# A change to a kernel

A Trainium2 kernel in raw Bass. Each change is traced through the code before it is run; then its result is given, and at the end why.

## The inputs

From the reference program:

~~~python
D_MODEL = 1024
BATCH = 1
SEQ = 512
DEPTH = 1
DEC_BATCH = 8
DEC_SEQ = 16
PAST_LEN = 128
CHUNK = 64
Q_BLOCK = 128
N_MIXERS = 2
SB_HEADS = 16
SB_HEAD_DIM = D_MODEL // SB_HEADS
RW_HEAD_DIM = 64
RW_HEADS = D_MODEL // RW_HEAD_DIM
DECAY_LORA = 64
AAA_LORA = 64
GATE_LORA = 160
N_EXPERTS = 16
N_GROUPS = 4
EXPERTS_PER_GROUP = N_EXPERTS // N_GROUPS
TOP_K = 2
D_EXPERT = 512
NORM_EPS = 1e-6
LNX_EPS = 64e-5
kernel_name = 'hybrid_stickbreak_rwkv7_grouped_moe_stream_step'
_drawn_inputs = setup_inputs
def setup_inputs(seed: int = 0) -> dict:
    key = jax.random.key(seed)
    ks = iter(jax.random.split(key, 48))
    f32 = jnp.float32
    nrm = lambda shape, scale: jax.random.normal(next(ks), shape, f32) * scale
    D = D_MODEL
    return {
        'x_prompt': nrm((BATCH, SEQ, D), 1.0),
        'x_sample': nrm((DEC_BATCH, DEC_SEQ, D), 1.0),
        'cache_sb_k': nrm((DEC_BATCH, PAST_LEN, SB_HEADS, SB_HEAD_DIM), 1.0),
        'cache_sb_v': nrm((DEC_BATCH, PAST_LEN, SB_HEADS, SB_HEAD_DIM), 1.0),
        'state_rw_wkv': nrm((DEC_BATCH, RW_HEADS, RW_HEAD_DIM, RW_HEAD_DIM), 0.5),
        'state_rw_shift': nrm((DEC_BATCH, 1, D), 1.0),
        'c_prompt': nrm((BATCH, D), 1.0),
        'c_sample': nrm((DEC_BATCH, D), 1.0),
        'ada_w': nrm((DEPTH, D, 6 * D), 0.5 * D ** -0.5),
        'ada_b': nrm((DEPTH, 6 * D), 0.02),
        'norm_mix_g': 1.0 + nrm((DEPTH, D), 0.02),
        'norm_ffn_g': 1.0 + nrm((DEPTH, D), 0.02),
        'final_norm_g': 1.0 + nrm((D,), 0.02),
        'sb_w_qkv': nrm((D, 3 * D), D ** -0.5),
        'sb_w_o': nrm((D, D), D ** -0.5),
        'rw_mu': jax.random.uniform(next(ks), (6, D), f32, 0.0, 1.0),
        'rw_w_r': nrm((D, D), D ** -0.5),
        'rw_w_k': nrm((D, D), D ** -0.5),
        'rw_w_v': nrm((D, D), D ** -0.5),
        'rw_w0': jax.random.uniform(next(ks), (D,), f32, -5.0, 0.0),
        'rw_w1': nrm((D, DECAY_LORA), D ** -0.5),
        'rw_w2': nrm((DECAY_LORA, D), 0.5 * DECAY_LORA ** -0.5),
        'rw_a0': nrm((D,), 0.3),
        'rw_a1': nrm((D, AAA_LORA), D ** -0.5),
        'rw_a2': nrm((AAA_LORA, D), 0.5 * AAA_LORA ** -0.5),
        'rw_g1': nrm((D, GATE_LORA), D ** -0.5),
        'rw_g2': nrm((GATE_LORA, D), GATE_LORA ** -0.5),
        'rw_k_k': 0.85 + nrm((D,), 0.02),
        'rw_k_a': 1.0 + nrm((D,), 0.02),
        'rw_r_k': nrm((RW_HEADS, RW_HEAD_DIM), 0.1),
        'rw_lnx_g': 1.0 + nrm((D,), 0.02),
        'rw_lnx_b': nrm((D,), 0.02),
        'rw_w_o': nrm((D, D), D ** -0.5),
        'router_w': nrm((D, N_EXPERTS), D ** -0.5),
        'router_bias': nrm((N_EXPERTS,), 0.01),
        'exp_w_gate': nrm((DEPTH, N_EXPERTS, D, D_EXPERT), D ** -0.5),
        'exp_w_up': nrm((DEPTH, N_EXPERTS, D, D_EXPERT), D ** -0.5),
        'exp_w_down': nrm((DEPTH, N_EXPERTS, D_EXPERT, D), D_EXPERT ** -0.5),
    }
def setup_inputs(seed=0):
    import zlib
    import numpy as np
    out = dict(_drawn_inputs(seed))
    spreads = {}
    factors = {'norm_mix_g': 3.01, 'final_norm_g': 2.883}
    for name, (base, spread) in spreads.items():
        noise = np.random.default_rng([zlib.crc32(name.encode()), seed]).standard_normal(out[name].shape)
        drawn = base * np.exp(spread * noise) if base else spread * noise
        out[name] = __import__('jax').numpy.asarray(drawn.astype(out[name].dtype))
    for name, factor in factors.items():
        out[name] = (out[name] * factor).astype(out[name].dtype)
    return out
~~~

## The kernel

This version passes the check below. Parts that the changes do not touch are left out, as marked.

~~~python
from contextlib import ExitStack
import concourse.bass as bass
from concourse import mybir
F32 = mybir.dt.float32
I32 = mybir.dt.int32
BF16 = mybir.dt.bfloat16
F32R = mybir.dt.float32r
ALU = mybir.AluOpType
ACT = mybir.ActivationFunctionType
AX_X = mybir.AxisListType.X
P = 128
D = 1024
KD = D // P
SEQ = 512
NS = 8
SS = 16
NSAM = NS * SS
PAST = 128
TOK = SEQ + NSAM
NT = TOK // P
NTP = SEQ // P
NC = 1 + NS
H = 16
HD = 64
NPAIR = H // 2
CW = 32
NG4 = P // CW
ADW = 512
BIAS_ROW = CW - 1
NE = 16
NGRP = 4
EPG = NE // NGRP
FE = 512
KF = FE // P
EPS = 1e-6
SCALE = HD ** -0.5
def stream_step(nc, io):
    with ExitStack() as ctx:
        build(nc, io, ctx)
def build(nc, io, ctx):
    def sb(name, shape, dt=F32, c=ctx):
        return c.enter_context(nc.sbuf_tensor(name, shape, dt))
    def next_place():
        return -(-nc.sbuf_base // 32) * 32
    def sem(name):
        return ctx.enter_context(nc.semaphore(name))
    x_tok = sb("x_tok", [P, NT, D])
    h_T_at = next_place()
    h_T = sb("h_T", [P, KD, TOK])
    ident = sb("ident", [P, P])
    sum_sel = sb("sum_sel", [P, NC])
    sel_tok_at = next_place()
# ... lines 53 to 99 left out
    ZC = 6 * 512
    ZH = ZC // 2
    SELF = 2048 + 256
    PAST_AT = SELF + P
# ... lines 104 to 122 left out
    MAX_SLOTS = NE + 2 * TOK // P - 1
# ... lines 124 to 155 left out
    TAB_E, TAB_N = 0, MAX_SLOTS + 1
    TAB_F = TAB_N + 1
    TAB_G = TAB_F + MAX_SLOTS + 1
    TAB_W = TAB_G + MAX_SLOTS + 1
    TAB_L = TAB_W + MAX_SLOTS + 1
    TAB = TAB_L + 1
# ... lines 162 to 171 left out
    phase_r.close()
    x_slot = sb("x_slot", [P, D])
    x_slotT_hi = sb("x_slotT_hi", [P, KD, P], F32R)
    x_slotT_lo = sb("x_slotT_lo", [P, KD, P], F32R)
    sig = sb("sig", [P, FE])
    hid = sb("hid", [P, FE])
    hidT = sb("hidT", [P, KF, P])
    y_slot = sb("y_slot", [P, D])
    RING = 4
    UK = KD // RING
# ... lines 182 to 187 left out
    ZIN = -(-(MAX_SLOTS + 1) // (NPAIR - 1))
    ZOUT = -(-(MAX_SLOTS - NE - 1) // (NPAIR - 1))
    slots_in = nc.dram_tensor("slots_in", [ZIN * (NPAIR - 1) * P, D], F32, kind="Internal").ap()
    slots_out = nc.dram_tensor("slots_out", [(NE + 1 + ZOUT * (NPAIR - 1)) * P, D], F32, kind="Internal").ap()
    slots_in_z = slots_in.rearrange("(p n) (a c) -> p (n a) c", p=P, a=2)
    slots_out_z = slots_out[NE * P:, :].rearrange("(p n) (a c) -> p (n a) c", p=P, a=2)
    def zero_rows(n):
        return zeros[:, :].unsqueeze(1).to_broadcast([P, 2 * n, D // 2])
    z = ctx.enter_context(nc.psum_tensor("z", [P, ZC], F32))
    fill_ps = ctx.enter_context(nc.psum_tensor("fill_ps", [P, 2, 512], F32))
    def zb(b, a=0, e=512):
        return z[:, 512 * b + a:512 * b + e]
    def blocks_of(buf, first, step, n):
        lo = first - first % step
        return buf[:, lo:lo + step * n].rearrange("p (n c) -> p n c", c=step)[:, :, first % step:first % step + P]
    def two_of(buf, first, step):
        return bass.AP(tensor=buf, offset=first, ap=[[ZC, P], [step, 2], [1, P]])
# ... lines 205 to 271 left out
    y_slot_stored = sem("y_slot_stored")
    zeros_stored = sem("zeros_stored")
    consts_b = sem("consts_b")
    scattered = sem("scattered")
    gathered = [sem(f"gathered{t}") for t in range(NT)]
    bias_loaded = sem("bias_loaded")
    rows_mm = sem("rows_mm")
    rows_kept = sem("rows_kept")
    rows_kept_act = sem("rows_kept_act")
    rows_hi_ready = sem("rows_hi_ready")
    rows_lo_ready = sem("rows_lo_ready")
    o_hi_ready = sem("o_hi_ready")
    o_lo_ready = sem("o_lo_ready")
    wo_hi_ready = sem("wo_hi_ready")
    wo_lo_ready = sem("wo_lo_ready")
    wo_used = sem("wo_used")
    proj_ready = sem("proj_ready")
    proj_kept = sem("proj_kept")
    proj_added = sem("proj_added")
    std2_ready = sem("std2_ready")
    std3_ready = sem("std3_ready")
    h2_ready = sem("h2_ready")
    h2T_mm = sem("h2T_mm")
    h2T_kept = sem("h2T_kept")
    route_mm = sem("route_mm")
    route_kept = sem("route_kept")
    logits_ready = sem("logits_ready")
    sig_exp = sem("sig_exp")
    route_step = sem("route_step")
    chosen_ready = sem("chosen_ready")
    places_mm = sem("places_mm")
    rows_known = sem("rows_known")
    slots_known = sem("slots_known")
    hi_ready = sem("hi_ready")
    table_set = sem("table_set")
    lo_ready = sem("lo_ready")
    unit_used = sem("unit_used")
    x_hi_ready = sem("x_hi_ready")
    x_slotT_mm = sem("x_slotT_mm")
    x_slotT_kept = sem("x_slotT_kept")
    gate_sig = sem("gate_sig")
    sig_step = sem("sig_step")
    hid_ready = sem("hid_ready")
    hidT_mm = sem("hidT_mm")
    hidT_kept = sem("hidT_kept")
    down_ready = sem("down_ready")
    y_slot_kept = sem("y_slot_kept")
    first_gathered = sem("first_gathered")
    mixed = sem("mixed")
    mix_kept = sem("mix_kept")
    x2_ready = sem("x2_ready")
    x2_last_ready = sem("x2_last_ready")
    y_ready = sem("y_ready")
    def phase_b_sync(sp):
        sp.wait_ge(ada_kept, 4 + NPAIR)
        sp.dma_start(mod_rows[BIAS_ROW:BIAS_ROW + 1, :, :].rearrange("p a n -> p (a n)"),
                     io["ada_b"][0:1, 2 * D:6 * D]).then_inc(bias_loaded, 16)
        sp.wait_ge(o_ready, NPAIR)
        sp.wait_ge(kv_stored, 64 * NPAIR)
        sp.dma_start(g_ffn[:, :], io["norm_ffn_g"].to_broadcast([P, D])).then_inc(rows_loaded, 16)
        sp.wait_ge(consts_b, 12)
        sp.dma_start(router_w[:, :, 0:NE], io["router_w"].rearrange("(k p) e -> p k e", p=P)).then_inc(rows_loaded, 16)
        sp.dma_start(router_b[:, :], io["router_bias"].unsqueeze(0).to_broadcast([P, NE])).then_inc(rows_loaded, 16)
        sp.wait_ge(proj_ready, 2 * NT)
        sp.wait_ge(rows_mm, 8)
        for i in range(2):
            load_expert(sp, i, 0, 0, None)
        sp.wait_ge(scattered, 16 * 2 * NT)
        sp.dma_start(x_slot[:, :], slots_in[0:P, :]).then_inc(x_slot_loaded, 16)
        load_expert(sp, 2, 0, 0, None)
        for i in range(2):
            sp.wait_ge(exp_loaded[i], 16)
            load_expert(sp, i, 1, 1, None)
        sp.wait_ge(x_slotT_mm, 1)
        sp.dma_start(x_slot[:, :], slots_in[P:2 * P, :]).then_inc(x_slot_loaded, 16)
        sp.wait_ge(exp_loaded[2], 16)
        load_expert(sp, 2, 1, 1, None)
        sp.wait_ge(slots_known, 1)
        n = sp.value_load(slot_tab[0:1, TAB_N:TAB_N + 1], min_val=NE, max_val=MAX_SLOTS)
        with sp.Fori(0, n) as j:
            after = sp.value_load(slot_tab[0:1, bass.ds(j + TAB_F, 1)], min_val=2, max_val=NE)
            then = sp.value_load(slot_tab[0:1, bass.ds(j + TAB_F + 1, 1)], min_val=2, max_val=NE)
            fetch = sp.value_load(slot_tab[0:1, bass.ds(j + TAB_G, 1)], min_val=2, max_val=NE - 1)
            def fetch_over(i):
                sp.wait_ge(exp_loaded[i], 16 * (j + 2))
                sp.nop(nofuse=True)
                load_expert(sp, i, fetch, fetch % 2, then != after)
            sp.wait_ge(lo_ready, (2 * RING) * j + RING)
            fetch_over(0)
            sp.wait_ge(lo_ready, (2 * RING) * (j + 1))
            fetch_over(1)
            sp.wait_ge(x_slotT_mm, j + 2)
            sp.dma_start(x_slot[:, :], slots_in[bass.ds((j + 2) * P, P), :]).then_inc(x_slot_loaded, 16)
            sp.wait_ge(y_slot_kept, j + 2)
            sp.dma_start(slots_out[bass.ds(j * P, P), :], y_slot[:, :]).then_inc(y_slot_stored, 16)
            sp.wait_ge(down_ready, j + 2)
            fetch_over(2)
        sp.wait_ge(x_slot_loaded, 16 * (n + 2))
        for i in range(3):
            sp.wait_ge(exp_loaded[i], 16 * (n + 2))
        sp.nop(nofuse=True)
        sp.dma_start(g_fin, io["final_norm_g"].unsqueeze(0).to_broadcast([P, D])).then_inc(rows_loaded, 16)
        for t in range(NT):
            sp.wait_ge(y_ready, t + 1)
            dst = yp_v[:, t, :] if t < NTP else ys_v
            sp.dma_start(dst, y_rows[:, t, 0, :]).then_inc(y_stored, 16)
        sp.wait_ge(y_stored, 16 * NT)
    def load_expert(sp, i, e, b, cond):
        more = {} if cond is None else {"cond": cond}
        dst = exp_w[:, bass.ds(b, 1), i * 4096:(i + 1) * 4096].rearrange("p b (k f) -> p b k f", f=(FE, FE, D)[i])
        src = io[("exp_w_gate", "exp_w_up", "exp_w_down")[i]][0].rearrange("e (k p) f -> p e k f", p=P)
        sp.dma_start(dst, src[:, bass.ds(e, 1)], **more).then_inc(exp_loaded[i], 16)
    def raw_unit(b, u):
        return exp_w[:, bass.ds(b, 1), u * UK * FE:(u + 1) * UK * FE]
    def hi_unit(act, b, u):
        act.activation(w_hi[:, u % RING, :].unsqueeze(1), raw_unit(b, u), ACT.Copy).then_inc(hi_ready, 1)
    def lo_unit(dve, b, u):
        dve.tensor_tensor(w_lo[:, u % RING, :].unsqueeze(1), raw_unit(b, u), w_hi[:, u % RING, :].bitcast(F32).unsqueeze(1),
                          ALU.subtract).then_inc(lo_ready, 1)
    def slot_expert(eng, j):
        return eng.value_load(slot_tab[0:1, bass.ds(j, 1)], min_val=0, max_val=NE - 1)
    def slot_fetched(eng, j):
        return eng.value_load(slot_tab[0:1, bass.ds(j + TAB_W, 1)], min_val=16, max_val=16 * (MAX_SLOTS + 2))
    def phase_b_pool(pool):
        pool.wait_ge(o_ready, NPAIR)
        pool.memset(router_w[:, :, :], 0.0).then_inc(consts_b, 1)
        pool.memset(expert_sel[:, :], 0.0).then_inc(consts_b, 1)
        pool.memset(ones_b[:, :], 1.0).then_inc(consts_b, 1)
        pool.memset(before_b[:, :], 1.0).then_inc(consts_b, 1)
        pool.memset(ones_e[:, :], 1.0).then_inc(consts_b, 1)
        pool.memset(cmp4[:, :, :, :], 0.0).then_inc(consts_b, 1)
        pool.iota(slot_iota[:, :], pattern=[[1, MAX_SLOTS + 1]], base=0, channel_multiplier=0).then_inc(consts_b, 1)
        pool.wait_ge(consts_b, 7)
        pool.affine_select(out=before_b[:, :], in_=before_b[:, :], compare_op=ALU.is_gt, fill=0.0, base=0,
                           pattern=[[1, P]], channel_multiplier=-1).then_inc(consts_b, 1)
        for g in range(NG4):
            pool.wait_ge(consts_b, 8 + g)
            pool.affine_select(out=expert_sel[:, :], in_=expert_sel[:, :], compare_op=ALU.not_equal, fill=1.0,
                               base=-CW * g, pattern=[[-1, NE]], channel_multiplier=1).then_inc(consts_b, 1)
        pool.wait_ge(zeros_stored, 32 * (NPAIR - 1))
        pool.wait_ge(rows_known, 1)
        for t in range(NT):
            for r in range(2):
                pool.indirect_dma_start(out=slots_in[:, :], out_offset=bass.IndirectOffsetOnAxis(ap=row_i[:, t, r:r + 1], axis=0),
                                        in_=h2_tok[:, t, :], in_offset=None).then_inc(scattered, 16)
        pool.wait_ge(slots_known, 1)
        n = pool.value_load(slot_tab[0:1, TAB_N:TAB_N + 1], min_val=NE, max_val=MAX_SLOTS)
        before_last = pool.value_load(slot_tab[0:1, TAB_L:TAB], min_val=NE - 1, max_val=MAX_SLOTS - 1)
        for r, slots in ((0, before_last), (1, n)):
            pool.wait_ge(y_slot_stored, slots * 16 + 16)
            pool.nop(nofuse=True)
            for t in range(NT):
                pool.indirect_dma_start(out=y_rows[:, t, r, :], out_offset=None, in_=slots_out[:, :],
                                        in_offset=bass.IndirectOffsetOnAxis(ap=row_i[:, t, r:r + 1], axis=0)
                                        ).then_inc(gathered[t] if r else first_gathered, 16)
        for t in range(NT - 1):
            pool.wait_ge(mix_kept, t + 1)
            pool.tensor_tensor(x_tok[:, t, :], x_tok[:, t, :], y_rows[:, t, 0, :], ALU.add).then_inc(x2_ready, 1)
    def rms(act, src, dst, done, count):
        act.activation(sq_tmp[:, :], src, ACT.Square, accum_out=dst).then_inc(sq_ready, 1)
        act.wait_ge(sq_ready, count)
        act.activation(dst, dst, ACT.Sqrt, scale=1.0 / D, bias=eps1[:, 0:1]).then_inc(done, 1)
    def phase_b_act(act):
        for r, dst in ((1, gate1), (3, shift2)):
            act.wait_ge(rows_mm, r + 1)
            act.activation(dst[:, 1, :], pair_ps(r), ACT.Copy).then_inc(rows_kept_act, 1)
        for k in range(NPAIR):
            if k < NPAIR - 1:
                act.wait_ge(wo_used, k + 1)
            else:
                act.wait_ge(proj_ready, NT)
            act.activation(wo_hi[:, k, :], w_o[:, k, D // 2:D], ACT.Copy).then_inc(wo_hi_ready, 1)
        for t in range(NT + 3):
            if t < NT:
                act.wait_ge(proj_added, NT + t + 1)
                rms(act, x_tok[:, t, :], std2[:, t:t + 1], std2_ready, NT + t + 1)
            if t >= 3:
                u = t - 3
                act.wait_ge(route_mm, u + 1)
                if u:
                    act.wait_ge(logits_ready, u)
                act.activation(logits_T[:, :], fill_ps[:, 1, 0:P], ACT.Copy).then_inc(route_kept, 1)
        act.activation(zero_a[:, :], eps1[:, :], ACT.Exp).then_inc(table_set, 1)
        act.wait_ge(logits_ready, NT)
        act.activation(s_e[:, :, :], fill_ps[:, 0, 0:NT * NE].rearrange("p (t e) -> p t e", e=NE), ACT.Exp,
                       scale=-1.0).then_inc(sig_exp, 1)
        act.wait_ge(exp_loaded[0], 16)
        for u in range(RING):
            hi_unit(act, 0, u)
        act.wait_ge(slots_known, 1)
        n = act.value_load(slot_tab[0:1, TAB_N:TAB_N + 1], min_val=NE, max_val=MAX_SLOTS)
        act.wait_ge(table_set, 1)
        act.activation(zero_a[:, :], eps1[:, :], ACT.Sigmoid).then_inc(table_set, 1)
        act.wait_ge(table_set, 2)
        act.activation(zero_a[:, :], eps1[:, :], ACT.Copy).then_inc(y_slot_kept, 1)
        act.wait_ge(y_slot_kept, 1)
        with act.Fori(0, n) as j:
            act.wait_ge(table_set, j + 2)
            act.activation(zero_a[:, :], eps1[:, :], ACT.Sigmoid).then_inc(table_set, 1)
            b = slot_expert(act, j) % 2
            act.wait_ge(exp_loaded[1], slot_fetched(act, j))
            for u in range(RING):
                act.wait_ge(unit_used, (2 * RING) * j + u + 1)
                hi_unit(act, b, RING + u)
            act.wait_ge(unit_used, (2 * RING) * j + RING)
            act.activation(sig[:, :], zb(0), ACT.Sigmoid).then_inc(gate_sig, 1)
            b = slot_expert(act, j + 1) % 2
            act.wait_ge(exp_loaded[0], slot_fetched(act, j + 1))
            for u in range(RING):
                act.wait_ge(unit_used, (2 * RING) * j + RING + u + 1)
                hi_unit(act, b, u)
            act.wait_ge(down_ready, j + 2)
            act.wait_ge(y_slot_stored, 16 * (j + 1))
            act.activation(y_slot[:, :], z[:, 1024:2048], ACT.Copy).then_inc(y_slot_kept, 1)
        act.wait_ge(table_set, n + 2)
        act.activation(zero_a[:, :], eps1[:, :], ACT.Sqrt).then_inc(table_set, 1)
        for t in range(NT - 1):
            act.wait_ge(x2_ready, t + 1)
            rms(act, x_tok[:, t, :], std2[:, t:t + 1], std3_ready, 2 * NT + t + 1)
        act.wait_ge(x2_last_ready, 1)
        rms(act, x_tok[:, NT - 1, :], std2[:, NT - 1:NT], std3_ready, 3 * NT)
    def rest_of_wo(dve, c, k):
        cols = slice(c * D // 2, (c + 1) * D // 2)
        dve.wait_ge(wo_hi_ready, c * NPAIR + k + 1)
        dve.tensor_tensor(wo_lo[:, k, cols], w_o[:, k, cols], wo_hi[:, k, :].bitcast(F32),
                          ALU.subtract).then_inc(wo_lo_ready, 1)
    def keep_rows(dve, rs):
        for r in rs:
            kind, part = r // 2, r % 2
            dve.wait_ge(rows_mm, r + 1)
            if kind == 2:
                dve.wait_ge(rows_loaded, 48)
                dve.scalar_tensor_tensor(out=scale2[:, part, :], in0=pair_ps(r), scalar=1.0, in1=g_ffn[:, :],
                                         op0=ALU.add, op1=ALU.mult).then_inc(rows_kept, 1)
            else:
                dst = {0: gate1, 1: shift2, 3: gate2}[kind]
                dve.tensor_copy(dst[:, part, :], pair_ps(r)).then_inc(rows_kept, 1)
    def add_projected(dve, q):
        c, t = divmod(q, NT)
        cols = slice(c * D // 2, (c + 1) * D // 2)
        dve.wait_ge(proj_ready, q + 1)
        if q == 0:
            dve.wait_ge(rows_kept, 4)
            dve.wait_ge(rows_kept_act, 2)
        else:
            dve.wait_ge(proj_added, q)
        dve.tensor_tensor(tmp[:, cols], zb(q % 4), gate1[:, t // NTP, cols], ALU.mult).then_inc(proj_kept, 1)
        dve.wait_ge(proj_kept, q + 1)
        dve.tensor_tensor(x_tok[:, t, cols], x_tok[:, t, cols], tmp[:, cols], ALU.add).then_inc(proj_added, 1)
    def phase_b_dve(dve):
        n_step = [0]
        def step(ins):
            n_step[0] += 1
            ins.then_inc(route_step, 1)
            dve.wait_ge(route_step, n_step[0])
# ... lines 527 to 556 left out
        def ranks(v, n, out):
            for j in range(EPG):
                for lo, hi, op in ((0, j, ALU.is_gt), (j + 1, EPG, ALU.is_ge)):
                    if hi > lo:
                        ins = dve.tensor_tensor(cmp4[:, 0:n, lo:hi, j], v[:, :, j:j + 1].to_broadcast([P, n, hi - lo]),
                                                v[:, :, lo:hi], op)
            step(ins)
            step(dve.tensor_reduce(out, cmp4[:, 0:n], AX_X, ALU.add))
# ... lines 565 to 581 left out
        dve.wait_ge(places_mm, 1)
        step(dve.tensor_copy(count[:, :], fill_ps[:, 1, NT * NE:(NT + 1) * NE]))
        step(dve.tensor_tensor(over[:, :, :], count[:, :].unsqueeze(2).to_broadcast([P, NE, NT]),
                               limits[:, :].unsqueeze(1).to_broadcast([P, NE, NT]), ALU.is_gt))
# ... lines 586 to 589 left out
        step(dve.tensor_scalar(base[:, :], base[:, :], float(P), None, ALU.mult))
        step(dve.tensor_tensor(rows[:, :, :], fill_ps[:, 1, 0:NT * NE].rearrange("p (t e) -> p t e", e=NE),
                               base[:, :].unsqueeze(1).to_broadcast([P, NT, NE]), ALU.add))
        step(dve.tensor_tensor(rows[:, :, :], rows[:, :, :], in_top[:, :, :], ALU.mult))
# ... lines 594 to 614 left out
        dve.tensor_copy(slot_tab[:, :], slot_f[:, :]).then_inc(slots_known, 1)
        for r, src in ((0, sel), (1, rows)):
            step(dve.tensor_tensor(r_tmp[:, :, :], src[:, :, :], row_f[:, :, r:r + 1].to_broadcast([P, NT, NE]), ALU.is_equal))
            step(dve.tensor_tensor(r_tmp[:, :, :], r_tmp[:, :, :], s_e[:, :, :], ALU.mult))
            step(dve.tensor_reduce(gates12[:, :, r], r_tmp[:, :, :], AX_X, ALU.add))
        dve.wait_ge(slots_known, 1)
        n = dve.value_load(slot_tab[0:1, TAB_N:TAB_N + 1], min_val=NE, max_val=MAX_SLOTS)
        def keep_slotT(j):
            dve.wait_ge(x_slotT_mm, j + 1)
            rows_T = z[:, 2048:3072].rearrange("p (k c) -> p k c", c=P)
            dve.tensor_copy(x_slotT_hi[:, :, :], rows_T).then_inc(x_hi_ready, 1)
            dve.wait_ge(x_hi_ready, j + 1)
            dve.tensor_tensor(x_slotT_lo[:, :, :], rows_T, x_slotT_hi[:, :, :].bitcast(F32),
                              ALU.subtract).then_inc(x_slotT_kept, 1)
        for t in range(NT):
            for r in range(2):
                step(dve.tensor_scalar(gate_diag[:, t, r, :], ident[:, :], gates12[:, t, r:r + 1], None, ALU.mult))
        keep_rows(dve, (6, 7))
        for u in range(RING):
# ... lines 634 to 638 left out
        with dve.Fori(0, n) as j:
# ... lines 640 to 647 left out
            for a in range(2):
                cols = slice(a * FE // 2, (a + 1) * FE // 2)
                dve.tensor_tensor(hid[:, cols], sig[:, cols], zb(1)[:, cols], ALU.mult).then_inc(hid_ready, 1)
            for a in range(2):
                dve.wait_ge(hidT_mm, 2 * j + a + 1)
                dve.tensor_copy(hidT[:, 2 * a:2 * a + 2, :],
                                fill_ps[:, a, 0:2 * P].rearrange("p (k c) -> p k c", c=P)).then_inc(hidT_kept, 1)
            keep_slotT(j + 1)
            b = slot_expert(dve, j + 1) % 2
            for u in range(RING):
                dve.wait_ge(hi_ready, (2 * RING) * (j + 1) + u + 1)
                lo_unit(dve, b, u)
        dve.wait_ge(rows_loaded, 64)
        for t in range(NT + 2):
            if t < NT:
                dve.wait_ge(mixed, t + 1)
                dve.tensor_tensor(y_rows[:, t, 0, :], mix_ps(t), gate2[:, t // NTP, :], ALU.mult).then_inc(mix_kept, 1)
            if t == NT - 1:
                dve.wait_ge(mix_kept, NT)
                dve.tensor_tensor(x_tok[:, t, :], x_tok[:, t, :], y_rows[:, t, 0, :], ALU.add).then_inc(x2_last_ready, 1)
            if t >= 2:
                u = t - 2
                dve.wait_ge(std3_ready, u + 1)
                step(dve.reciprocal(rstd[:, u:u + 1], std2[:, u:u + 1]))
                dve.scalar_tensor_tensor(out=y_rows[:, u, 0, :], in0=x_tok[:, u, :], scalar=rstd[:, u:u + 1],
                                         in1=g_fin, op0=ALU.mult, op1=ALU.mult).then_inc(y_ready, 1)
    def pair_ps(r):
        b = 2 * (r % 3) if r < 6 else 2 * (7 - r)
        return z[:, 512 * b:512 * b + 1024]
    def mix_ps(t):
        if t == 3:
            return fill_ps[:, :, :].rearrange("p a n -> p (a n)")
        return z[:, 1024 * (t % 4):1024 * (t % 4) + 1024]
    def phase_b_pe(pe):
        def acc(out, lhsT, rhs, start=False, stop=False):
            return pe.matmul(out, lhsT, rhs, start=start, stop=stop, skip_group_check=True)
        def spread(r):
            kind, part = r // 2, r % 2
            for c in range(2):
                j, out = 2 * kind + c, pair_ps(r)[:, 512 * c:512 * c + 512]
                if kind < 3:
                    pe.wait_ge(rows_lo_ready, j + 1)
                    acc(out, sel_tok_r[:, part, :], rows_hi[:, j, :], start=True)
                    mm = acc(out, sel_tok_r[:, part, :], rows_lo[:, j, :], stop=True)
                else:
                    mm = acc(out, sel_tok_r[:, part, :].bitcast(F32), mod_rows[:, j, :], start=True, stop=True)
            mm.then_inc(rows_mm, 1)
        pe.wait_ge(ada_kept, 4 + NPAIR)
        pe.wait_ge(bias_loaded, 16)
        pe.wait_ge(o_kept, 1 + NPAIR)
        pe.wait_ge(sel_ready, 1)
        for r in range(6):
            if r == 4:
                pe.wait_ge(rows_kept_act, 1)
            elif r >= 3:
                pe.wait_ge(rows_kept, r // 2)
            spread(r)
        def project_out(q):
            c, t = divmod(q, NT)
            if q == 0:
                pe.wait_ge(rows_kept, 3)
                pe.wait_ge(rows_kept_act, 2)
                pe.wait_ge(o_lo_ready, NPAIR)
            elif q >= 4:
                pe.wait_ge(proj_kept, q - 3)
            toks = slice(t * P, (t + 1) * P)
            for k in range(NPAIR):
                if t == 0:
                    pe.wait_ge(wo_lo_ready, c * NPAIR + k + 1)
                acc(zb(q % 4), o_hi[:, k, toks], wo_hi[:, k, :], start=(k == 0))
                acc(zb(q % 4), o_hi[:, k, toks], wo_lo[:, k, 512 * c:512 * c + 512])
                mm = acc(zb(q % 4), o_lo[:, k, toks], wo_hi[:, k, :], stop=(k == NPAIR - 1))
                if q == NT - 1 and k < NPAIR - 1:
                    mm.then_inc(wo_used, 1)
            mm.then_inc(proj_ready, 1)
        def turn_h2(u):
            pe.wait_ge(h2_ready, u + 1)
            if u:
                pe.wait_ge(h2T_kept, u)
            else:
                pe.wait_ge(rows_kept, 4)
            for k in range(KD):
                mm = pe.transpose(z[:, 2048 + k * P:2048 + (k + 1) * P], h2_tok[:, u, k * P:(k + 1) * P], ident[:, :])
            mm.then_inc(h2T_mm, 1)
        def route(u):
            pe.wait_ge(h2T_kept, u + 1)
            if u:
                pe.wait_ge(route_kept, u)
            for k in range(KD):
                g = k % NG4
                mm = acc(fill_ps[CW * g:CW * g + CW, 1, 0:P], router_w[:, k, :],
                         h_T[:, k, u * P:(u + 1) * P], start=(k < NG4), stop=(k >= NG4))
            mm.then_inc(route_mm, 1)
        def sum_route(u):
            pe.wait_ge(route_kept, u + 1)
            acc(fill_ps[:, 0, NE * u:NE * (u + 1)], logits_T[:, :], expert_sel[:, :],
                start=(u == 0), stop=True).then_inc(logits_ready, 1)
        for q in range(NT):
            project_out(q)
        for t in range(NT + 4):
            if t < NT:
                project_out(NT + t)
            if t == NT:
                spread(6)
            if t == NT + 1:
                pe.wait_ge(proj_kept, 2 * NT)
                spread(7)
            if 2 <= t < NT + 2:
                turn_h2(t - 2)
            if 3 <= t < NT + 3:
                route(t - 3)
            if t >= 4:
                sum_route(t - 4)
        pe.wait_ge(chosen_ready, 1)
        for t in range(NT + 1):
            for u in range(min(t, NT - 1) + 1):
                mm = acc(fill_ps[:, 1, NE * t:NE * (t + 1)], before_b[:, :] if u == t else ones_b[:, :],
                         chosen_b[:, u, :], start=(t == 0), stop=(u == min(t, NT - 1)))
        mm.then_inc(places_mm, 1)
        def turn_slot(ks):
            for k in ks:
                mm = pe.transpose(z[:, 2048 + k * P:2048 + (k + 1) * P], x_slot[:, k * P:(k + 1) * P], ident[:, :])
            return mm
        pe.wait_ge(x_slot_loaded, 16)
        turn_slot(range(KD)).then_inc(x_slotT_mm, 1)
        pe.transpose(fill_ps[:, 0, 0:P], ident[:, :], ident[:, :]).then_inc(down_ready, 1)
        pe.wait_ge(slots_known, 1)
        n = pe.value_load(slot_tab[0:1, TAB_N:TAB_N + 1], min_val=NE, max_val=MAX_SLOTS)
        with pe.Fori(0, n) as j:
            b = slot_expert(pe, j) % 2
            fetched = slot_fetched(pe, j)
            pe.wait_ge(x_slotT_kept, j + 1)
            pe.wait_ge(hid_ready, 2 * j + 1)
            for i in range(2):
                for u in range(RING):
                    pe.wait_ge(lo_ready, (2 * RING) * j + i * RING + u + 1)
                    for k in range(UK * u, UK * (u + 1)):
                        cols = slice((k - UK * u) * FE, (k - UK * u + 1) * FE)
                        acc(zb(i), x_slotT_hi[:, k, :], w_hi[:, u, cols], start=(k == 0))
                        acc(zb(i), x_slotT_hi[:, k, :], w_lo[:, u, cols])
                        mm = acc(zb(i), x_slotT_lo[:, k, :], w_hi[:, u, cols], stop=(k == KD - 1))
                    mm.then_inc(unit_used, 1)
            pe.wait_ge(x_slot_loaded, 16 * (j + 2))
            turn_slot(range(KD // 2))
            for a in range(2):
                pe.wait_ge(hid_ready, 2 * j + a + 2)
                for k in range(2):
                    mm = pe.transpose(fill_ps[:, a, k * P:(k + 1) * P], hid[:, (2 * a + k) * P:(2 * a + k + 1) * P], ident[:, :])
                mm.then_inc(hidT_mm, 1)
                mm = turn_slot(range(4 + 2 * a, 6 + 2 * a))
            mm.then_inc(x_slotT_mm, 1)
            pe.wait_ge(exp_loaded[2], fetched)
            pe.wait_ge(y_slot_kept, j + 1)
            for c in range(2):
                for k in range(KF):
                    if c == 0 and k % 2 == 0:
                        pe.wait_ge(hidT_kept, 2 * j + k // 2 + 1)
                    mm = acc(zb(2 + c), hidT[:, k, :],
                             exp_w[:, bass.ds(b, 1), 8192 + k * D + c * 512:8192 + k * D + (c + 1) * 512],
                             start=(k == 0), stop=(k == KF - 1))
            mm.then_inc(down_ready, 1)
        pe.wait_ge(hid_ready, 2 * n + 1)
        pe.wait_ge(y_slot_kept, n + 1)
        pe.wait_ge(x_slotT_kept, n + 1)
        pe.wait_ge(first_gathered, 16 * NT)
        def mix(t, r):
            for c in range(2):
                cols = slice(512 * c, 512 * c + 512)
                mm = acc(mix_ps(t)[:, cols], gate_diag[:, t, r, :], y_rows[:, t, r, cols], start=(r == 0), stop=(r == 1))
            return mm
        for t in range(4):
            mix(t, 0)
        for t in range(NT):
            if t == 2:
                pe.wait_ge(mix_kept, 1)
                mix(4, 0)
            pe.wait_ge(gathered[t], 16)
            mix(t, 1).then_inc(mixed, 1)
    FILLS = 9
    block = ctx.enter_context(nc.Block())
    @block.sync
    def _(sp):
        sp.dma_start(c_rows[0:1, :], io["c_prompt"]).then_inc(c_loaded, 16)
        sp.dma_start(c_rows[1:NC, :], io["c_sample"]).then_inc(c_loaded, 16)
        sp.dma_start(in_rows[0:6 * KD, :], io["ada_b"].rearrange("o (k p) -> (o k) p", p=P)).then_inc(c_loaded, 16)
        sp.dma_start(in_rows[6 * KD:7 * KD, :], io["norm_mix_g"].rearrange("o (k p) -> (o k) p", p=P)).then_inc(c_loaded, 16)
        sp.dma_start(in_rows[7 * KD:8 * KD, :], io["norm_ffn_g"].rearrange("o (k p) -> (o k) p", p=P)).then_inc(c_loaded, 16)
        sp.dma_start(x_tok[:, 0:NTP, :], xp_v).then_inc(x_loaded, 16)
        sp.dma_start(x_tok[:, NTP, :], xs_v).then_inc(x_loaded, 16)
        for j in range(4):
            sp.dma_start(ada_w[:, j] if j < 3 else ada_w3[:, :, :], ada_v[:, :, j * ADW:(j + 1) * ADW]).then_inc(ada_loaded[j], 16)
        def load_pair(p, first):
            if not first:
                sp.wait_ge(fill_ready, (p - 1) * FILLS + 4)
            for c in range(3):
                sp.dma_start(w_pair[:, c], qkv_v[:, :, bass.ds(p * P + c * D, P)]).then_inc(wqkv_loaded[c], 16)
            if not first:
                sp.wait_ge(fill_ready, (p - 1) * FILLS + 6)
            sp.dma_start(past_k[:, :, :], ck_v[:, :, bass.ds(p * P, P)]).then_inc(past_k_loaded, 16)
        def store_pair(p):
            sp.wait_ge(fill_kept, (p + 1) * FILLS)
            c = bass.ds(p * P, P)
            sp.dma_start(kp_v[:, :, c], k_tok[:, 0:NTP, :]).then_inc(kv_stored, 16)
            sp.dma_start(vp_v[:, :, c], v_tok[:, 0:NTP, :]).then_inc(kv_stored, 16)
            sp.dma_start(ks_v[:, c], k_tok[:, NTP, :]).then_inc(kv_stored, 16)
            sp.dma_start(vs_v[:, c], v_tok[:, NTP, :]).then_inc(kv_stored, 16)
        load_pair(0, True)
        sp.dma_start(past_v[:, :, :], cv_v[:, :, 0:P]).then_inc(past_v_loaded, 16)
        sp.wait_ge(ada_mm, 1)
        sp.dma_start(ada_w[:, 0], ada_v[:, :, 4 * ADW:5 * ADW]).then_inc(ada_loaded[0], 16)
        sp.dma_start(slots_out_z[:, 0:2, :], zero_rows(1)).then_inc(y_slot_stored, 16)
        load_pair(1, False)
        def serve_pair(p, more):
            sp.dma_start(slots_in_z[:, bass.ds(p * 2 * ZIN, 2 * ZIN), :], zero_rows(ZIN)).then_inc(zeros_stored, 16)
            sp.dma_start(slots_out_z[:, bass.ds(p * 2 * ZOUT + 2, 2 * ZOUT), :], zero_rows(ZOUT)).then_inc(zeros_stored, 16)
            store_pair(p)
            if more:
                load_pair(p + 2, False)
            sp.wait_ge(o_ready, p + 1)
            sp.dma_start(past_v[:, :, :], cv_v[:, :, bass.ds((p + 1) * P, P)]).then_inc(past_v_loaded, 16)
            sp.wait_ge(ada_mm, p + 5)
            sp.dma_start(ada_w[:, 0], ada_v[:, :, bass.ds((p + 5) * ADW, ADW)]).then_inc(ada_loaded[0], 16)
        with sp.Fori(0, NPAIR - 2) as p:
            serve_pair(p, True)
        serve_pair(NPAIR - 2, False)
        sp.wait_ge(fill_ready, NPAIR * FILLS)
        sp.dma_start(w_o, wo_v).then_inc(wo_loaded, 16)
        store_pair(NPAIR - 1)
        phase_b_sync(sp)
    @block.gpsimd
    def _(pool):
        pool.memset(ident[:, :], 0.0).then_inc(consts_set, 1)
        pool.memset(sum_sel[:, :], 0.0).then_inc(consts_set, 1)
        pool.memset(sel_tok[:, :, :], 0.0).then_inc(consts_set, 1)
        pool.memset(ntri[:, :], -1.0).then_inc(consts_set, 1)
        pool.memset(nones[:, :], -1.0).then_inc(consts_set, 1)
        pool.memset(eps1[:, :], EPS).then_inc(consts_set, 1)
        pool.memset(zeros[:, :], 0.0).then_inc(consts_set, 1)
        pool.memset(c_T[:, :, :], 0.0).then_inc(consts_set, 1)
        pool.wait_ge(consts_set, 8)
        pool.affine_select(out=ident[:, :], in_=ident[:, :], compare_op=ALU.not_equal, fill=1.0, base=0,
                           pattern=[[-1, P]], channel_multiplier=1).then_inc(consts_set, 1)
        pool.affine_select(out=ntri[:, :], in_=ntri[:, :], compare_op=ALU.is_ge, fill=0.0, base=0,
                           pattern=[[-1, P]], channel_multiplier=1).then_inc(consts_set, 1)
        for g in range(NG4):
            pool.wait_ge(consts_set, 10 + 3 * g)
            pool.affine_select(out=sum_sel[:, :], in_=sum_sel[:, :], compare_op=ALU.not_equal, fill=1.0,
                               base=-CW * g, pattern=[[-1, NC]], channel_multiplier=1).then_inc(consts_set, 1)
            pool.affine_select(out=sel_tok[:, 0, :], in_=sel_tok[:, 0, :], compare_op=ALU.not_equal, fill=1.0,
                               base=-CW * g, pattern=[[0, P]], channel_multiplier=1).then_inc(consts_set, 1)
            pool.affine_select(out=sel_tok[:, 1, :], in_=sel_tok[:, 1, :], compare_op=ALU.not_equal, fill=1.0,
                               base=-CW * g - 1, pattern=[[-1, NS], [0, SS]],
                               channel_multiplier=1).then_inc(consts_set, 1)
        pool.wait_ge(consts_set, 10 + 3 * NG4)
        pool.affine_select(out=sel_tok[:, :, :], in_=sel_tok[:, :, :], compare_op=ALU.not_equal, fill=1.0,
                           base=-BIAS_ROW, pattern=[[0, 2], [0, P]], channel_multiplier=1).then_inc(consts_set, 1)
        def causal(buf, half):
            for first, step, n in (((0, 512, 3), (1408, 512, 1)), ((1536, 384, 2), (2048, 256, 4)))[half]:
                v = buf[:, first:first + P] if n == 1 else blocks_of(buf, first, step, n)
                last = pool.affine_select(out=v, in_=v, compare_op=ALU.is_gt, fill=0.0, base=0,
                                          pattern=[[0, n], [1, P]] if n > 1 else [[1, P]], channel_multiplier=-1)
            return last
        def mask(buf, ready, done, p):
            pool.wait_ge(ready, 2 * p + 1)
            pool.nop(nofuse=True)
            causal(buf, 0).then_inc(done, 1)
            pool.wait_ge(ready, 2 * p + 2)
            pool.nop(nofuse=True)
            causal(buf, 1).then_inc(done, 1)
            pool.wait_ge(done, 3 * p + 2)
            pool.nop(nofuse=True)
            v = blocks_of(buf, SELF, 512, 2).rearrange("p a (s q) -> p a s q", s=NS)
            pool.affine_select(out=v, in_=v, compare_op=ALU.is_ge, fill=0.0, base=0,
                               pattern=[[0, 2], [-SS, NS], [0, SS]], channel_multiplier=1).then_inc(done, 1)
# ... lines 922 to 938 left out
        def split_w(p, cs=range(3)):
            for c in cs:
                act.wait_ge(wqkv_loaded[c], 16 * (p + 1))
                act.activation(wp_hi[:, c], w_pair[:, c], ACT.Copy).then_inc(wp_hi_ready, 1)
# ... lines 943 to 996 left out
    def _(dve):
# ... lines 998 to 1000 left out
        dve.wait_ge(consts_set, 8)
        dve.tensor_copy(c_T[:, :, 0:NC], fill_ps[:, 0, 0:KD * NC].rearrange("p (k c) -> p k c", c=NC)).then_inc(setup_T_used, 1)
        dve.tensor_copy(ada_bT[:, :], fill_ps[:, 0, 128:128 + 6 * KD]).then_inc(setup_T_used, 1)
        dve.tensor_copy(norm_gT[:, :], fill_ps[:, 0, 128 + 6 * KD:128 + 8 * KD]).then_inc(setup_T_used, 1)
        dve.wait_ge(consts_set, 10)
        dve.tensor_copy(ntri_r[:, :], ntri[:, :]).then_inc(tri_ready, 1)
# ... lines 1007 to 1009 left out
        for j in range(4):
            dve.wait_ge(ada_mm, j + 1)
            dve.tensor_copy(mod_rows[:, j, :], fill_ps[:, 1, :]).then_inc(ada_kept, 1)
        dve.wait_ge(mod_T_mm, 1)
        dve.tensor_tensor(mod_T[:, :, :], fill_ps[:, 0, 0:2 * KD * NC].rearrange("p (k c) -> p k c", c=NC),
                          ada_bT[:, 0:2 * KD].unsqueeze(2).to_broadcast([P, 2 * KD, NC]), ALU.add).then_inc(small_dve, 1)
        dve.wait_ge(small_dve, 1)
# ... lines 1017 to 1020 left out
        def split_w(p, cs=range(3)):
            for c in cs:
                dve.wait_ge(wp_hi_ready, 3 * p + c + 1)
                dve.tensor_tensor(wp_lo[:, c], w_pair[:, c], wp_hi[:, c].bitcast(F32), ALU.subtract).then_inc(wp_lo_ready, 1)
# ... lines 1025 to 1036 left out
        def keep(p, f):
            dve.wait_ge(fill_ready, p * FILLS + f + 1)
            src = fill_ps[:, f % 2, :]
            blocks = src.rearrange("p (s k) -> p s k", k=P)
            if f == 0:
                ins = dve.tensor_scalar(q_T[:, 0:SEQ], src, SCALE, None, ALU.mult)
            elif f == 1:
                ins = dve.tensor_copy(k_T[:, 0:SEQ], src)
            elif f == 2:
                ins = dve.tensor_copy(v_T[:, :], src)
            elif f == 3:
                ins = dve.tensor_copy(qkv_s[:, :, :], blocks[:, 0:3])
# ... lines 1049 to 1054 left out
            elif f == 8:
                dve.tensor_copy(k_tok[:, NTP, :], qkv_s[:, 1, :])
                dve.tensor_copy(v_tok[:, NTP, :], qkv_s[:, 2, :])
                dve.tensor_scalar(q_T[:, SEQ:TOK], src[:, 0:P], SCALE, None, ALU.mult)
                ins = dve.tensor_copy(k_T[:, SEQ:TOK], src[:, P:2 * P])
            ins.then_inc(fill_kept, 1)
        keep(0, 0)
        for a in range(2):
# ... lines 1063 to 1065 left out
            for k in range(4 * a, 4 * a + 4):
                hv = h_T[:, k, SEQ:TOK].rearrange("p (s q) -> p s q", q=SS)
                src = zb(2 + a, 128 * (k % 4), 128 * (k % 4) + 128).rearrange("p (s q) -> p s q", q=SS)
                dve.tensor_tensor(hv, src, scale_T[:, k, 1:NC].unsqueeze(2).to_broadcast([P, NS, SS]),
                                  ALU.mult).then_inc(hT_ready, 1)
        for k in range(KD):
# ... lines 1072 to 1078 left out
        def keep_slice(p):
            dve.wait_ge(ada_mm, p + 5)
            dve.tensor_copy(mod_rows[:, bass.ds(p, 1), :], fill_ps[:, 1, :].unsqueeze(1)).then_inc(ada_kept, 1)
        def rest_of_o(k):
            dve.wait_ge(o_hi_ready, k + 1)
            dve.tensor_tensor(o_lo[:, k, :], o_T[:, k, :], o_hi[:, k, :].bitcast(F32), ALU.subtract).then_inc(o_lo_ready, 1)
# ... lines 1085 to 1158 left out
    def _(pe):
        def ada_slice(src, out):
            for k in range(KD):
                g = k % NG4
                mm = pe.matmul(out[CW * g:CW * g + CW, :], c_T[:, k, :], src[:, k, :],
                               start=(k < NG4), stop=(k >= NG4), skip_group_check=True)
            return mm
        def transposes(srcs, out):
            for i, s in enumerate(srcs):
                mm = pe.transpose(out[:, i * P:(i + 1) * P], s, ident[:, :])
            return mm
        pe.wait_ge(consts_set, 11 + 3 * NG4)
        pe.wait_ge(c_loaded, 80)
        pe.wait_ge(silu_ready, 1)
        for k in range(KD):
            pe.transpose(fill_ps[:, 0, k * NC:(k + 1) * NC], c_rows[0:NC, k * P:(k + 1) * P], ident[0:NC, 0:NC])
        pe.transpose(fill_ps[:, 0, 128:128 + 64], in_rows, ident[0:64, 0:64]).then_inc(setup_T, 1)
        def slice_by_channel(j):
            pe.wait_ge(ada_kept, j + 1)
            for k in range(4 * j, 4 * j + 4):
                mm = pe.matmul(fill_ps[:, 0, k * NC:(k + 1) * NC], mod_rows[:, j, (k % 4) * P:(k % 4 + 1) * P],
                               sum_sel[:, :], start=(k == 0), stop=True, skip_group_check=True)
            return mm
        pe.wait_ge(setup_T_used, 3)
        for j in range(4):
            pe.wait_ge(ada_loaded[j], 16)
            if j >= 1:
                pe.wait_ge(ada_kept, j)
            ada_slice(ada_w[:, j] if j < 3 else ada_w3, fill_ps[:, 1, :]).then_inc(ada_mm, 1)
            if j >= 1:
                slice_by_channel(j - 1)
# ... lines 1190 to 1197 left out
        def project(p, f, first=False):
            out = fill_ps[:, f % 2, :]
            if f == 0 and not first:
                pe.wait_ge(fill_kept, p * FILLS)
# ... lines 1202 to 1225 left out
            elif f < 8:
                src = (k_T, v_T)[f - 6]
                mm = transposes([src[:, t * P:(t + 1) * P] for t in range(NTP)], out)
            else:
                mm = transposes([qkv_s[:, 0, :], qkv_s[:, 1, :]], out)
            mm.then_inc(fill_ready, 1)
        def acc(out, lhsT, rhs, start=False, stop=False):
            return pe.matmul(out, lhsT, rhs, start=start, stop=stop, skip_group_check=True)
        def acc(out, lhsT, rhs, start=False, stop=False):
            return pe.matmul(out, lhsT, rhs, start=start, stop=stop, skip_group_check=True)
# ... lines 1236 to 1238 left out
            def score(h, bank, a, k, queries, start):
                d = slice(HD * h, HD * h + HD)
                n = queries.stop - queries.start
                return acc(zb(bank + h, a, a + n), k[d], q_T[d, queries], start=start)
# ... lines 1243 to 1276 left out
        def values(p):
            pe.wait_ge(w_masked, 3 * p + 3)
            pe.wait_ge(past_v_loaded, 16 * (p + 1))
            for kb in range(NTP):
                for h in range(2):
                    src = (512 * h, 1024 + 512 * h, 2048 + 512 * h, 1408 + 512 * h)[kb]
                    n = SEQ - kb * P
                    acc(z[HD * h:HD * h + HD, kb * P:SEQ], v_tok[:, kb, HD * h:HD * h + HD],
                        ew_w[:, src:src + n], start=(kb == 0))
            for h in range(2):
                acc(z[HD * h:HD * h + HD, 512:640], v_tok[:, NTP, HD * h:HD * h + HD],
# ... lines 1288 to 1294 left out
        def attend(p, more):
            def modulate():
                pe.wait_ge(ada_loaded[0], 16 * (p + 2))
                ada_slice(ada_w[:, 0], fill_ps[:, 1, :]).then_inc(ada_mm, 1)
            scores(p)
            if more:
# ... lines 1301 to 1327 left out
_INS = ["x_prompt", "x_sample", "cache_sb_k", "cache_sb_v", "c_prompt", "c_sample", "ada_w", "ada_b",
        "norm_mix_g", "norm_ffn_g", "final_norm_g", "sb_w_qkv", "sb_w_o", "router_w", "router_bias",
        "exp_w_gate", "exp_w_up", "exp_w_down"]
_OUTS = {"y_prompt": (1, SEQ, D), "y_sample": (NS, SS, D), "k_prompt": (1, SEQ, H, HD), "v_prompt": (1, SEQ, H, HD),
         "k_sample": (NS, SS, H, HD), "v_sample": (NS, SS, H, HD)}
def kernel(**inputs):
# ... lines 1334 to 1337 left out
    arrays, io = {}, {}
    for name in _INS:
        a = _np.ascontiguousarray(inputs[name])
        arrays[f"in_{name}"] = a
        io[name] = nc.dram_tensor(f"in_{name}", a.shape, mybir.dt.from_np(a.dtype), kind="ExternalInput").ap()
    for name, shape in _OUTS.items():
        io[name] = nc.dram_tensor(f"out_{name}", shape, F32, kind="ExternalOutput").ap()
# ... lines 1345 to 1349 left out
~~~

## The check

Each version is built for the chip and then run in the instruction-level simulator with its race detector on. The run must end, and the outputs must be finite and agree with the reference within bounds. A version can fail by a data race, a semaphore race, a deadlock, NaN or inf, wrong values, a read of memory that it has not written, or a refusal by the build. The simulator fills memory that was never written with NaN and refuses most reads of bytes that still belong to an earlier tile.

## Change 1, to the kernel above

~~~diff
--- before.py
+++ after.py
@@ -379,7 +379,7 @@
     def load_expert(sp, i, e, b, cond):
         more = {} if cond is None else {"cond": cond}
         dst = exp_w[:, bass.ds(b, 1), i * 4096:(i + 1) * 4096].rearrange("p b (k f) -> p b k f", f=(FE, FE, D)[i])
-        src = io[("exp_w_gate", "exp_w_up", "exp_w_down")[i]][0].rearrange("e (k p) f -> p e k f", p=P)
+        src = io[("exp_w_gate", "exp_w_up", "exp_w_down")[i]][0].rearrange("e (p k) f -> p e k f", p=P)
         sp.dma_start(dst, src[:, bass.ds(e, 1)], **more).then_inc(exp_loaded[i], 16)
     def raw_unit(b, u):
         return exp_w[:, bass.ds(b, 1), u * UK * FE:(u + 1) * UK * FE]
@@ -766,7 +766,7 @@
         mm.then_inc(places_mm, 1)
         def turn_slot(ks):
             for k in ks:
-                mm = pe.transpose(z[:, 2048 + k * P:2048 + (k + 1) * P], x_slot[:, k * P:(k + 1) * P], ident[:, :])
+                mm = pe.transpose(z[:, 2048 + k * P:2048 + (k + 1) * P], x_slot[:, :].rearrange("p (c k) -> p k c", k=KD)[:, k, :], ident[:, :])
             return mm
         pe.wait_ge(x_slot_loaded, 16)
         turn_slot(range(KD)).then_inc(x_slotT_mm, 1)
@@ -792,7 +792,7 @@
             for a in range(2):
                 pe.wait_ge(hid_ready, 2 * j + a + 2)
                 for k in range(2):
-                    mm = pe.transpose(fill_ps[:, a, k * P:(k + 1) * P], hid[:, (2 * a + k) * P:(2 * a + k + 1) * P], ident[:, :])
+                    mm = pe.transpose(fill_ps[:, a, k * P:(k + 1) * P], hid[:, :].rearrange("p (c k) -> p k c", k=KF)[:, 2 * a + k, :], ident[:, :])
                 mm.then_inc(hidT_mm, 1)
                 mm = turn_slot(range(4 + 2 * a, 6 + 2 * a))
             mm.then_inc(x_slotT_mm, 1)
~~~

### Trace

1. Hunks in order.
 - `load_expert`: the DRAM view of all three expert weights changes from `(k p)` to `(p k)`. It touches `exp_w` contents; the destination shape and `exp_loaded[i]` stay.
 - `turn_slot`: the transpose input becomes columns `8c + k` of `x_slot` (KD = 8). The output `z[:, 2048 + k*P ...]` stays.
 - `hid` transposes: the input becomes columns `4c + (2a + k)` of `hid` (KF = 4). The output `fill_ps[:, a, k*P ...]` and `hidT_mm` stay.

2. Do the DMA shapes still fit? For gate and up, 1024 rows split as p = 128, k = 8, giving `p e k f` = [128,1,8,512] after the slice. The destination is 4096 columns with f = 512, so [128,1,8,512]. For down, 512 rows give k = 4, f = 1024, also 4096 columns. The last dim is contiguous, and partitions come from dim 0 of `exp_w`. This closes.

3. Do the products still agree? For gate and up, partition p of chunk k now holds weight row 8p + k. `turn_slot` puts column 8c + k of `x_slot` on partition c of chunk k. `x_slotT_hi[:, k, :]` and `w_hi[:, u, cols]` therefore share the row index. Unit u holds chunks 2u and 2u+1 as before, and the hi/lo splits are elementwise.
 For down, partition p of chunk k holds row 4p + k. `hidT[:, k, :]` holds `hid` column 4c + k, and the matmul reads `8192 + k * D + c * 512`. The sum over all 512 rows is the same set, so the permutation is consistent provided the inputs are complete.

4. Are the strided operands legal on the PE? `rearrange("p (c k) -> p k c", k=KD)[:, k, :]` yields [128,128] with a step of 8 fp32 elements, and for `hid` a step of 4. Partitions step one row and the later dim is an element step inside the row, as the Trainium skill's SBUF page requires. The last column is 8*127 + 7 = 1023, or 4*127 + 3 = 511; both are in bounds.

5. Is all of `x_slot` present when a strided chunk is read? Before the loop the PE does `wait_ge(x_slot_loaded, 16)`; in trip j it does `wait_ge(x_slot_loaded, 16 * (j + 2))`. Each load is one whole-tile DMA worth 16. The next load goes out only after `x_slotT_mm`, which rises after chunks 6 and 7. At j = 0 the wait is 32 for the second load, issued after `x_slotT_mm` 1. Reading across the full row is therefore covered.

6. Is all of `hid` present when a strided chunk is read? DVE writes it in halves: `cols = slice(a * FE // 2, (a + 1) * FE // 2)`, each ending in `.then_inc(hid_ready, 1)`. Half 0 is columns 0–255 and half 1 is 256–511.
 PE waits `hid_ready, 2 * j + 1` at the head of the trip, then `2 * j + a + 2` before each transpose pair. At j = 0 the head wait needs 1 before any half exists, so there is a base count of 1, whose increment is among left-out lines. The final wait `2 * n + 1` fits one base increment plus two per trip. Value 2 then means half 0 done, and value 3 means both done.

7. Trip j = 0, a = 0: PE passes at `hid_ready` >= 2 and transposes chunks 0 and 1. Chunk 0 reads columns 0, 4, ..., 508; columns 256 to 508 belong to half 1, whose increment makes the count 3. The old read was columns 0–255 only, exactly half 0. For a = 1 the wait is 3, which covers the whole row. A middle trip j = 5 waits 12 for a = 0 while half 1 makes 13; the last trip j = n-1 waits 2n while half 1 makes 2n+1. Every trip has the same hole.

8. Could something else order DVE's half-1 write before the a = 0 read? The PE instructions between are `wait_ge(x_slot_loaded, ...)`, fed by SP's DMA, and `turn_slot(range(KD // 2))`, which waits on nothing from DVE. `x_slot_loaded` for trip j depends on `x_slotT_mm`, an earlier PE event. The `unit_used` chain runs from PE to ACT. The engines have independent streams joined only by semaphores, per the Trainium skill's architecture page. No line orders half 1 ahead of the read. DVE writes half 1 immediately after half 0, just when `hid_ready` releases PE, so the pair is unordered on SBUF.

9. Reverse direction: DVE's next-trip write of `hid` follows its `hidT_mm` waits for both a values, so that side holds. `hidT` chunks 2a and 2a+1 are still copied from `fill_ps[:, a, ...]`.

10. Ranking: the unordered access to `hid[:, 256:512]` exists on every schedule and from the first trip. Stale or unwritten columns feeding wrong values are a consequence that depends on timing. The layout algebra itself is sound. The forecast is a data race between DVE's second `hid` half and PE's a = 0 transposes.

Verdict before the run: it fails with a data race (chance of passing: 4 in 100).

### Result

The version failed with a data race.

~~~text
RaceCondition: Single-core race (core 0)
READ(hid) without proper synchronization with prior op WRITE(hid) which is DVE instruction #426, but this READ is only synchronized with DVE instructions through #425.
Prior Instruction I-1760 : DVE TensorTensor out=[dt.float32@hid_set+256:[[512, 128], [1, 256]]] in=[dt.float32@sig_set+256:[[512, 128], [1, 256]], dt.float32@z_set+768:[[3072, 128], [1, 256]]] op=AluOpType.mult  update:S[hid_ready]++1
Current Instruction I-3085 :  PE Matmult wait:S[hid_ready]>=R[PE_tmp_3082] out=[dt.float32@fill_ps_set:[[1024, 128], [1, 128]]] in=[dt.float32@ident_set:[[128, 128], [1, 128]], dt.float32@hid_set:[[512, 128], [4, 128]]] start_tensor_calc=True stop_tensor_calc=True is_transpose=True tile_size=(128, 128) tile_position=(0, 0) 
~~~

## Trying a fix

Step 7 found this fault: the unsynchronized write, DVE #426, is half 1 (`hid_set+256`), and PE I-3085 reads `hid` at step 4 across both halves, synchronized only through #425. The a = 0 wait must count both increments: `2 * j + 3`.

~~~diff
--- before.py
+++ after.py
@@ -791,5 +791,5 @@
             turn_slot(range(KD // 2))
             for a in range(2):
-                pe.wait_ge(hid_ready, 2 * j + a + 2)
+                pe.wait_ge(hid_ready, 2 * j + 3)
                 for k in range(2):
                     mm = pe.transpose(fill_ps[:, a, k * P:(k + 1) * P], hid[:, :].rearrange("p (c k) -> p k c", k=KF)[:, 2 * a + k, :], ident[:, :])
~~~

Both passes now wait until the base increment and both halves of trip j have counted, so every strided column is written first. DVE issues the halves with no wait on PE between them, so no deadlock should arise. Next-trip writes of `hid` still follow both `hidT_mm` waits. The main risk is a second fault in the permuted weights or in `x_slot`, but their indices agree and each `x_slot` load is awaited whole. Chance of passing: 94 in 100.

The patched version passed the check.

The run confirms that `2 * j + 3` closes the race with the three view changes kept; it tested the hunks of change 1 only together, and the patched version was not run on a chip. The patch cures the fault: both passes read columns of both halves. It gives up the overlap of the a = 0 transposes with DVE's second half. Writing each DVE half as columns `4c + 2a` and `4c + 2a + 1` would be another place (not run). The forecast's "base increment" is inferred from printed waits.

## Why change 1 failed

A semaphore wait covers only the writes ordered before the increments it counts, and a reader must be ordered after every write to what its operand touches. Before the change, chunks `2 * a` and `2 * a + 1` were contiguous and lay inside half `a`, so `2 * j + a + 2` was enough for each pass.

A chip would be exposed too: by the Trainium skill's architecture page the engines run in parallel and are ordered only by semaphores, so PE could read old columns 256–511 (not run).

The trace in hindsight. The forecast of a data race was right, and step 7 decided it. The result bears out the base count that step 6 inferred from the printed waits: the a = 0 wait reached the first half and no further. The patched version passed with all three view changes in place, in line with the shapes of step 2 and the algebra of step 3.

Step 8 does not weigh every path by which DVE could order the read: it leaves out the trip's earlier DVE-fed waits on `x_slotT_kept` and `lo_ready`. Neither orders half 1, because half 1 multiplies `zb(1)`, which the matmuls behind those waits write, so the step's conclusion stands.

To carry over. When a change turns a contiguous slice of a buffer written in pieces into a strided one, check that each read is ordered after the writes of every piece the stride now touches, not only of the piece the old slice lay in.
